# A change to a kernel

A Trainium2 kernel in raw Bass. Each change is traced through the code before it is run; then its result is given, and at the end why.

## The inputs

From the reference program:

~~~python
D_MODEL = 1024
BATCH = 1
SEQ = 1024
DEPTH = 2
N_META = 16
N_A_LAYERS = DEPTH // 2
N_B_LAYERS = DEPTH - N_A_LAYERS
SSM_GROUP = 16
SSM_GROUPS = D_MODEL // SSM_GROUP
SSM_STATE = 64
DT_MIN = 1e-3
DT_MAX = 1e-1
HEAD_DIM = 64
N_Q_HEADS = D_MODEL // HEAD_DIM
N_KV_HEADS = 4
GQA_GROUP = N_Q_HEADS // N_KV_HEADS
KV_DIM = N_KV_HEADS * HEAD_DIM
WINDOW = 128
BLOCK = 128
PAD_FRONT = BLOCK - N_META
NEG = -1e30
N_EXPERT_GROUPS = 4
EXPERTS_PER_GROUP = 8
N_EXPERTS = N_EXPERT_GROUPS * EXPERTS_PER_GROUP
TOP_K = 2
D_EXPERT = D_MODEL // 2
MOE_BLOCK = 128
RMS_EPS = 1e-6
kernel_name = 'yoco_s5_swa_sink_hier_moe'
F32 = jnp.float32
_drawn_inputs = setup_inputs
def setup_inputs(seed: int = 0) -> dict:
    key = jax.random.key(seed)
    ks = iter(jax.random.split(key, 40))
    nrm = lambda shape, s: jax.random.normal(next(ks), shape, F32) * s
    G, P, C = SSM_GROUPS, SSM_STATE, SSM_GROUP
    a_im0 = jnp.pi * jnp.arange(P, dtype=F32)
    return {
        'x': nrm((BATCH, SEQ, D_MODEL), 1.0),
        'meta_tokens': nrm((N_META, D_MODEL), 1.0),
        'norm_mix': 1.0 + nrm((DEPTH, D_MODEL), 0.02),
        'norm_ffn': 1.0 + nrm((DEPTH, D_MODEL), 0.02),
        'norm_kv': 1.0 + nrm((D_MODEL,), 0.02),
        'norm_final': 1.0 + nrm((D_MODEL,), 0.02),
        'ssm_a_re': -0.5 * jnp.exp(nrm((N_A_LAYERS, G, P), 0.05)),
        'ssm_a_im': a_im0 + nrm((N_A_LAYERS, G, P), 0.01),
        'ssm_log_dt': jax.random.uniform(next(ks), (N_A_LAYERS, G), F32,
                                         minval=math.log(DT_MIN), maxval=math.log(DT_MAX)),
        'ssm_b_re': nrm((N_A_LAYERS, G, P, C), (2 * C) ** -0.5),
        'ssm_b_im': nrm((N_A_LAYERS, G, P, C), (2 * C) ** -0.5),
        'ssm_c_re': nrm((N_A_LAYERS, G, C, P), P ** -0.5),
        'ssm_c_im': nrm((N_A_LAYERS, G, C, P), P ** -0.5),
        'ssm_d': nrm((N_A_LAYERS, D_MODEL), 1.0),
        'ssm_w_glu': nrm((N_A_LAYERS, D_MODEL, 2 * D_MODEL), D_MODEL ** -0.5),
        'w_kv': nrm((D_MODEL, 2 * KV_DIM), D_MODEL ** -0.5),
        'b_kv': nrm((2 * KV_DIM,), 0.01),
        'w_q': nrm((N_B_LAYERS, D_MODEL, D_MODEL), D_MODEL ** -0.5),
        'b_q': nrm((N_B_LAYERS, D_MODEL), 0.01),
        'attn_sinks': nrm((N_B_LAYERS, N_Q_HEADS), 1.0),
        'w_o': nrm((N_B_LAYERS, D_MODEL, D_MODEL), D_MODEL ** -0.5),
        'b_o': nrm((N_B_LAYERS, D_MODEL), 0.01),
        'moe_w_grp': nrm((DEPTH, D_MODEL, N_EXPERT_GROUPS), D_MODEL ** -0.5),
        'moe_b_grp': nrm((DEPTH, N_EXPERT_GROUPS), 0.01),
        'moe_w_exp': nrm((DEPTH, D_MODEL, N_EXPERTS), D_MODEL ** -0.5),
        'moe_b_exp': nrm((DEPTH, N_EXPERTS), 0.01),
        'moe_w_gate': nrm((DEPTH, N_EXPERTS, D_MODEL, D_EXPERT), D_MODEL ** -0.5),
        'moe_w_up': nrm((DEPTH, N_EXPERTS, D_MODEL, D_EXPERT), D_MODEL ** -0.5),
        'moe_w_down': nrm((DEPTH, N_EXPERTS, D_EXPERT, D_MODEL), D_EXPERT ** -0.5),
    }
def setup_inputs(seed=0):
    import zlib
    import numpy as np
    out = dict(_drawn_inputs(seed))
    spreads = {}
    factors = {'norm_kv': 3.253,
     'norm_final': 7.325,
     'ssm_a_re': 39.04,
     'b_q': 6.917,
     'attn_sinks': 5.462,
     'b_kv': 6.367,
     'b_o': 5.643}
    for name, (base, spread) in spreads.items():
        noise = np.random.default_rng([zlib.crc32(name.encode()), seed]).standard_normal(out[name].shape)
        drawn = base * np.exp(spread * noise) if base else spread * noise
        out[name] = __import__('jax').numpy.asarray(drawn.astype(out[name].dtype))
    for name, factor in factors.items():
        out[name] = (out[name] * factor).astype(out[name].dtype)
    return out
~~~

## The kernel

This version passes the check below. Parts that the changes do not touch are left out, as marked.

~~~python
import math
from contextlib import ExitStack
import numpy as np
import concourse.bass as bass
from concourse import mybir
F32 = mybir.dt.float32
F32R = mybir.dt.float32r
F16 = mybir.dt.float16
I32 = mybir.dt.int32
U32 = mybir.dt.uint32
ALU = mybir.AluOpType
ACT = mybir.ActivationFunctionType
AX = mybir.AxisListType
D = 1024
# ... lines 15 to 17 left out
P = 128
DC = D // P
XT = SEQ // P
EPS = 1e-6
G = 64
C = 16
S = 64
# ... lines 25 to 37 left out
N_YC = 4
# ... lines 39 to 47 left out
    def sem(name):
        sems.append(nc.alloc_semaphore(name=prefix + name))
        return sems[-1]
# ... lines 51 to 56 left out
def make_identity(nc, pool, ident, sem):
    nc.gpsimd.memset(ident[:], 0.0).then_inc(sem, 1)
# ... lines 59 to 61 left out
def phase_mixer(nc, t):
    NT = XT + 1
# ... lines 64 to 78 left out
    with ExitStack() as ctx:
        def sb(name, shape, dt=F32):
            return ctx.enter_context(nc.sbuf_tensor("mix_" + name, shape, dt))
# ... lines 82 to 86 left out
        sem = semaphore_source(nc, ctx, "mix_")
# ... lines 88 to 123 left out
        HALF = 4 * RW // 2
# ... lines 125 to 139 left out
        ident = sb("ident", [P, P])
# ... lines 141 to 145 left out
        ss = sb("ss", [P, NT])
        rstd = sb("rstd", [P, NT])
# ... lines 148 to 187 left out
        def _(sp):
            for q, src in enumerate((t["ssm_a_re"][0], t["ssm_a_im"][0])):
                sp.dma_start(l_raw[:, q, :], src.rearrange("(j r) p -> j (r p)", r=2)).then_inc(lam_in, 16)
            sp.dma_start(ldt, t["ssm_log_dt"][0].rearrange("(j r) -> j r", r=2)).then_inc(lam_in, 16)
            for x, src in enumerate((t["norm_mix"][0], t["ssm_d"][0])):
                sp.dma_start(gd[:, x, :], src.rearrange("(g c) -> g c", c=C)).then_inc(gd_in, 16)
# ... lines 194 to 196 left out
            for q in range(L):
                sp.dma_start(xs[:, q, :], t["x"][0].rearrange("(n s) d -> s n d", s=L)[L - 1 - q]).then_inc(x_in[q], 16)
                if q == 3:
                    for x, src in enumerate((t["ssm_b_re"][0], t["ssm_b_im"][0])):
                        for r in range(2):
                            sp.dma_start(b_raw[r * S:(r + 1) * S, x],
                                         src.rearrange("(j r) p c -> r p j c", r=2)[r]).then_inc(b_in, 16)
            for x, src in enumerate((t["ssm_c_re"][0], t["ssm_c_im"][0])):
                sp.dma_start(c_raw[:, x], src.rearrange("(a g) c p -> (g c) a p", a=8)).then_inc(c_in, 16)
# ... lines 206 to 225 left out
            for i in range(NT):
                n = tile_rows(i)
                src = t["x"][0, i * P:(i + 1) * P, :] if i < XT else t["meta_tokens"]
                sp.dma_start(h[0:n, i, :], src).then_inc(h_in, 16)
# ... lines 230 to 242 left out
            sp.dma_start(t["gain"][:, :], t["norm_ffn"][0].partition_broadcast(P)).then_inc(gain_in, 16)
            sp.wait_ge(gain_in, 16)
        @block.gpsimd
        def _(pool):
# ... lines 247 to 274 left out
        def _(act):
# ... lines 276 to 283 left out
            nc.scalar.activation(xm_sq, xm, ACT.Square, accum_out=ss[0:N_META, XT:NT]).then_inc(squares_done, 1)
            for q in range(L):
                if q == 4:
# ... lines 287 to 292 left out
                    nc.scalar.mul(xm, xm, rstd[0:N_META, XT:NT]).then_inc(xn_done, 1)
                    norm_inputs(0)
                act.wait_ge(x_in[q], 16)
                nc.scalar.activation(sq[:, q], xs[:, q, :], ACT.Square,
                                     accum_out=ss[:, q:q + 1]).then_inc(squares_done, 1)
# ... lines 298 to 306 left out
            for j in range(J + 1):
                if j == 22:
                    act.wait_ge(pb_done, 1)
                    for o, a, src, sign in ((0, 0, pb_r, 1.0), (0, 1, pb_i, -1.0), (1, 0, pb_i, 1.0), (1, 1, pb_r, 1.0)):
                        nc.scalar.mul(rot[:, o].rearrange("p (e q j) k -> p q e j k", q=2, j=4)[:, a],
                                      src.rearrange("p k (e j) -> p e j k", j=4), sign).then_inc(rot_set, 1)
# ... lines 313 to 386 left out
        def _(dve):
# ... lines 388 to 470 left out
            def powers_of(e, a_r, a_i, o_r, o_i, k0, n, sign, done):
# ... lines 472 to 477 left out
                part = tmp[:, 0:J8 * n * C].rearrange("p (j k c) -> p j k c", k=n, c=C)
# ... lines 479 to 483 left out
                V.tensor_tensor(di, di, part, ALU.add if sign > 0 else ALU.subtract).then_inc(done, 1)
# ... lines 485 to 503 left out
            for i in range(1, BLK):
                prev = st_a[:, i - 1].rearrange("p e a b -> p (e a) b").unsqueeze(1).to_broadcast([P, 2, 2 * J, NBLK])
                link(V.tensor_tensor(pr1, rot[:, :, :, 0:1].to_broadcast([P, 2, 2 * J, NBLK]), prev, ALU.mult))
                halves = pr1.rearrange("p o a b -> p (o a b)").rearrange("p (x q m) -> p x q m", q=2, m=M1)
# ... lines 508 to 513 left out
            for b in range(1, NBLK - 1):
# ... lines 515 to 518 left out
                halves = prc.rearrange("p o a -> p (o a)").rearrange("p (x q j) -> p x q j", q=2, j=4)
# ... lines 520 to 580 left out
        def _(pe):
            T = nc.tensor
            rows = [slice(r * S, (r + 1) * S) for r in range(2)]
# ... lines 584 to 590 left out
            T.transpose(psr[0:C, 1, 0:G], gd[:, 1, :], ident[0:G, 0:G]).then_inc(gd_t, 1)
# ... lines 592 to 641 left out
            for u in range(J8):
# ... lines 643 to 653 left out
                for r in range(2):
                    last = T.matmul(psr[0:C, (2 * u + r) % 4, :].rearrange("p (g m) -> p g m", g=4)[:, :, 0:C],
                                    ident[0:C, 0:C], dd[:, h_groups(2 * u + r), :], start=False, stop=True)
                last.then_inc(h_mm, 1)
            def outputs(u):
# ... lines 659 to 661 left out
                for jj in range(2):
# ... lines 663 to 666 left out
                    for part, ca in enumerate((ca_re, ca_ni)):
                        for r in range(2):
                            last = T.matmul(out[r], ca[rows[r], j, 1:, :].rearrange("p k c -> p (k c)"),
                                            st_n[rows[r], 8 * (u // 2) + 4 * part + j % 4, :], start=False, stop=(part == 1))
                last.then_inc(y_mm, 1)
            def to_chunks(v):
# ... lines 673 to 675 left out
                for s in range(4):
                    last = T.transpose(pst[:, 0, 512 * (v % 2) + P * s:512 * (v % 2) + P * (s + 1)],
                                       z1[:, v % 2, s, 2:NCH], ident[:])
                last.then_inc(a_mm, 1)
            def to_channels(c):
# ... lines 681 to 683 left out
                for s in range(L):
                    for r in range(2):
                        last = T.transpose(pst[:, 1, 512 * r:512 * (r + 1)].rearrange("p (n s) -> p s n", s=L)[:, s],
                                           z_cb[rows[r], s].rearrange("p g c -> p (g c)"), ident[rows[r], rows[r]])
                last.then_inc(b_mm, 1)
            pe.wait_ge(carries_begun, 1)
            for _ in range(30):
                T.matmul(pst[:, 1, 512:512 + P], ident[:], ident[:], start=True, stop=True)
# ... lines 692 to 709 left out
            for c in range(DC):
# ... lines 711 to 718 left out
                if c == 3:
                    pe.wait_ge(zm_set, NU)
                    pe.wait_ge(z_lo_done, 2 * CB)
                    T.transpose(pst[:, 1, 0:P], zm[:].rearrange("p n g -> p (n g)"), ident[:]).then_inc(zm_mm, 1)
# ... lines 723 to 735 left out
N_EXP = N_GRP * E_GRP
# ... lines 737 to 740 left out
DH = 64
# ... lines 742 to 757 left out
def projections(nc, t, sb, sem, ident, mhalf, ss, rstd, ps_x, acc):
    NT = XT + 1
    NC = W_KV + DC
    K0, Q0 = W_KV // 2, W_KV
    h, q_t, k_t, v_sb, gates = t["h"], t["q_t"], t["k_t"], t["v_sb"], t["gates"]
    w_raw, w_hi, w_lo = t["w_raw"], t["w_hi"], t["w_lo"]
    sq = t["gain"]
# ... lines 765 to 771 left out
    x_hi, x_lo = (nc.alloc_sbuf_tensor_at(f"prj_x_{x}", [P, DC, TOK], F32R, offset=x_at + q * 4 * DC * TOK)
                  for q, x in enumerate(("hi", "lo")))
    yc = nc.alloc_sbuf_tensor_at("prj_yc", [P, N_YC, 2, D], F32, offset=t["qkv_at"])
    xn = nc.alloc_sbuf_tensor_at("prj_xn", [P, 2, D], F32, offset=t["qkv_end"])
    yc_in = [sem(f"prj_yc_in{b}") for b in range(N_YC)]
# ... lines 777 to 779 left out
    h_new, squares_done, ss_scaled, rstd_done, xn_done, xt_mm, xt_hi, xt_lo = (
        sem("prj_" + x) for x in ("h_new", "squares_done", "ss_scaled", "rstd_done", "xn_done", "xt_mm", "xt_hi",
# ... lines 782 to 790 left out
    def jobs_to(n):
        return max(k for k, job in enumerate(jobs) if job[0] == (n if n >= K0 else 0)) + 1
# ... lines 793 to 796 left out
    def project_sp(sp):
        for j in range(NT):
            i, n = TILE_ORDER[j], tile_rows(TILE_ORDER[j])
            if j >= N_YC:
                sp.wait_ge(h_new, 2 * (j - N_YC + 1))
            sp.dma_start(yc[0:n, j % N_YC], y_pairs[2 * i * P:2 * (i * P + n), :].rearrange("(p k) d -> p k d", k=2)
                         ).then_inc(yc_in[j % N_YC], 16)
# ... lines 804 to 815 left out
    def project_pool(pool):
        G_ = nc.gpsimd
        for j, i in enumerate(TILE_ORDER):
            n = tile_rows(i)
            pool.wait_ge(squares_done, j + 1)
            G_.tensor_scalar(ss[0:n, i:i + 1], ss[0:n, i:i + 1], 1.0 / D, EPS, ALU.mult, ALU.add).then_inc(ss_scaled, 1)
            pool.wait_ge(ss_scaled, j + 1)
            G_.tensor_tensor(rstd[0:n, i:i + 1], ss[0:n, i:i + 1], mhalf[0:n, :], ALU.pow).then_inc(rstd_done, 1)
# ... lines 824 to 833 left out
    def project_act(act):
        A = nc.scalar
        A.dma_start(bv[:, :], t["b_kv"][KV:].partition_broadcast(P)).then_inc(bias_in, 16)
        A.dma_start(bk[:, :], t["b_kv"][0:KV].rearrange("(c p) -> p c", p=P),
                    allow_slow_non_contiguous=True).then_inc(bias_in, 16)
        A.dma_start(bq[:, :], t["b_q"][0].rearrange("(c p) -> p c", p=P),
                    allow_slow_non_contiguous=True).then_inc(bias_in, 16)
        A.dma_start(g_q[:, :], t["norm_mix"][1].rearrange("(p c) -> p c", c=DC)).then_inc(gain_in, 16)
        def squares(j):
            i, n = TILE_ORDER[j], tile_rows(TILE_ORDER[j])
            act.wait_ge(h_new, 2 * (j + 1))
            if j:
                act.wait_ge(squares_done, j)
            A.activation(sq[0:n, :], h[0:n, i, :], ACT.Square, accum_out=ss[0:n, i:i + 1]).then_inc(squares_done, 1)
        def hi_part(j):
            act.wait_ge(xt_mm, j + 1)
            A.copy(split(x_hi, TILE_ORDER[j]), turned(j)).then_inc(xt_hi, 1)
        def normalize(j):
# ... lines 852 to 855 left out
            A.activation(xn[0:n, j % 2, :], h[0:n, i, :], ACT.Copy, scale=rstd[0:n, i:i + 1]).then_inc(xn_done, 1)
# ... lines 857 to 862 left out
        for n in range(Q0, NC):
            act.wait_ge(gained, n - Q0 + 1)
            A.copy(w_hi[:, n % W_KV], w_raw[:, n % W_KV]).then_inc(w_hi_done, 1)
    def project_dve(dve):
        V = nc.vector
        def combine(j):
            i, n = TILE_ORDER[j], tile_rows(TILE_ORDER[j])
            dve.wait_ge(yc_in[j % N_YC], 16 * (j // N_YC + 1))
            for k in range(2):
                V.scalar_tensor_tensor(h[0:n, i, :], yc[0:n, j % N_YC, k, :], gates[0:n, k, i:i + 1],
                                       h[0:n, i, :], ALU.mult, ALU.add).then_inc(h_new, 1)
                dve.wait_ge(h_new, 2 * j + k + 1)
# ... lines 875 to 882 left out
        def store(k):
# ... lines 884 to 888 left out
            elif n < Q0:
# ... lines 890 to 895 left out
                for r in range(2):
                    rows = slice(r * DH, (r + 1) * DH)
                    for src, col, w in pieces:
                        last = V.tensor_scalar(k_t[rows, 2 * (n - K0) + r, col:col + w], a[rows, src:src + w],
                                               bk[rows, n - K0:n - K0 + 1], None, ALU.add)
# ... lines 901 to 920 left out
    def project_pe(pe):
        T = nc.tensor
        def turn(j):
# ... lines 924 to 927 left out
            for c in range(DC):
                last = T.transpose(ps_x[j % 2][:, c * P:c * P + n],
                                   xn[0:n, j % 2, :].rearrange("p (m c) -> p c m", c=DC)[:, c, :], ident[0:n, 0:n])
            last.then_inc(xt_mm, 1)
        def product(k):
# ... lines 933 to 935 left out
            for c in range(DC):
# ... lines 937 to 944 left out
                for s, (stationary, moving) in enumerate(pairs):
# ... lines 946 to 960 left out
def phase_moe(nc, t, layer, out=None):
    NT = XT + 1 if layer == 0 else XT
    last_layer = out is not None
    KC = DC // 2
    FW = FC // 2
    XTR = 2 * T_ALL // P
# ... lines 967 to 971 left out
    NB = 6
    h = t["h"]
    xn_dram, y_dram = t[f"xn_dram{layer}"], t[f"y_dram{layer}"]
# ... lines 975 to 977 left out
    with ExitStack() as ctx:
        def sb(name, shape, dt=F32):
            return ctx.enter_context(nc.sbuf_tensor(f"moe{layer}_{name}", shape, dt))
        def ps(name, banks):
            return ctx.enter_context(nc.psum_tensor(f"moe{layer}_{name}", [P, banks * 512], F32))
        sem = semaphore_source(nc, ctx, f"moe{layer}_")
        hi, lo = (sb(x, [P, 3, KC * F], F32R) for x in ("hi", "lo"))
        work = sb("work", [P, 5 * D])
        ident = sb("ident", [P, P])
# ... lines 987 to 994 stand in the diff
        ones = sb("ones", [P, P], F16)
        tri = sb("tri", [P, P], F16)
        xn = work[:, 0:XB * D].rearrange("p (b d) -> p b d", b=XB)
        gain = t["gain"]
        xt_r = work[:, 3 * D:5 * D].rearrange("p (b c m) -> p b c m", b=2, c=DC)
        w_rt = sb("w_rt", [P, DC, N_GRP + N_EXP])
        b_rt = sb("b_rt", [N_LG, 1])
        col = {x: sb(x, [P, NT]) for x in ("gmax", "mwg", "pg", "m1", "m2", "e2", "tmpc", "e0")}
        gates = sb("gates", [P, 2, NT]) if last_layer else t["gates"]
# ... lines 1004 to 1030 left out
        after = sb("after", [1, XTR, N_EXP])
# ... lines 1032 to 1040 left out
        xg = sb("xg", [P, D])
# ... lines 1042 to 1047 left out
        ps_r = (ps_xt, ps_y)
        by_tile = ps_ht[:, 0:(NT + 1) * N_EXP].rearrange("p (e i) -> p i e", e=N_EXP)
        ps_lg = (ps_m, ps_g)
        lg = ps_u[:, 0:NT * N_LG].rearrange("p (i n) -> p i n", n=N_LG)
# ... lines 1052 to 1058 left out
        iotas_set, tiles_done, oh_done, slot_mm, rows_ready, list_ready = (
            sem(x) for x in ("iotas_set", "tiles_done", "oh_done", "slot_mm", "rows_ready", "list_ready"))
        raw_in = [sem(f"raw_in{k}") for k in range(6)]
        hi_done, lo_done, w_used = (sem(x) for x in ("hi_done", "lo_done", "w_used"))
        ix_step, xg_in, xt_mm, xt_hi, xt_lo, silu_done, hid_done, ht_mm, ht_hi, ht_lo, y_done, y_out = (
            sem(x) for x in ("ix_step", "xg_in", "xt_mm", "xt_hi", "xt_lo", "silu_done", "hid_done",
                             "ht_mm", "ht_hi", "ht_lo", "y_done", "y_out"))
# ... lines 1066 to 1074 stand in the diff
        slot_parts = [range(6 * b, min(6 * b + 6, 2 * NT)) for b in range(-(-2 * NT // 6))]
        def rows(i):
            return tile_rows(i)
        def lg_buffer(i):
            return i % 3 if i < XT else 3
        block = ctx.enter_context(nc.Block())
        @block.sync
        def _(sp):
            def load(k, expert):
                if k < 4:
                    src = (w_gate, w_up)[k // 2][expert][:, KC * (k % 2):KC * (k % 2 + 1), :]
                else:
                    src = w_down[expert][:, FW * (k - 4):FW * (k - 3), :]
                sp.dma_start(raw[:, k, :].rearrange("p (c f) -> p c f", c=KC if k < 4 else FW),
                             src).then_inc(raw_in[k], 16)
# ... lines 1090 to 1097 left out
            for i in range(NT):
                sp.wait_ge(xn_done, i + 1)
                sp.dma_start(xn_dram[i * P:i * P + rows(i), :], xn[0:rows(i), i % XB, :]).then_inc(xn_out[i % XB], 16)
                if i < NB:
# ... lines 1102 to 1106 left out
            n_q = sp.value_load(n_more[0:1, 0:1], min_val=0, max_val=XTR) + N_EXP
            def load_of(k, tile, number):
                expert = sp.value_load(tile_exp[0:1, bass.ds(tile, 1)], min_val=0, max_val=N_EXP - 1)
                for i, kk in enumerate(k):
                    sp.wait_ge(lo_done, number + (i - NB + 1))
                    sp.wait_ge(list_ready, 2)
                    src_e = bass.ds(expert, 1)
                    if kk < 4:
                        src = (w_gate, w_up)[kk // 2][src_e][:, :, KC * (kk % 2):KC * (kk % 2 + 1), :]
                    else:
                        src = w_down[src_e][:, :, FW * (kk - 4):FW * (kk - 3), :]
                    sp.dma_start(raw[:, kk, :].rearrange("p (c f) -> p c f", c=KC if kk < 4 else FW),
                                 src.rearrange("o p c f -> (o p) c f")).then_inc(raw_in[kk], 16)
            with sp.Fori(2, n_q) as e:
                load_of(range(4), e, e * 6)
                load_of(range(4, 6), e - 1, e * 6 + 4)
            last_expert = sp.value_load(tile_exp[0:1, bass.ds(n_q - 1, 1)], min_val=0, max_val=N_EXP - 1)
            for k in range(2):
                sp.wait_ge(lo_done, n_q * 6 + (k - 5))
# ... lines 1126 to 1129 left out
            if last_layer:
                sp.dma_start(gain[:, :], t["norm_final"].partition_broadcast(P)).then_inc(gain_in, 16)
            else:
                sp.dma_start(g_kv[:, :], t["norm_kv"].rearrange("(p c) -> p c", c=DC)).then_inc(wkv_in, 16)
                sp.wait_ge(lo_done, n_q * 6 + (-2))
                for n in range(W_KV):
                    sp.dma_start(t["w_raw"][:, n], kv_columns(t, n)).then_inc(wkv_in, 16)
            sp.wait_ge(y_free, n_q + 1)
            if not last_layer:
# ... lines 1139 to 1148 stand in the diff
                    sp.dma_start(out[0, i * P:(i + 1) * P, :], h[:, i, :]).then_inc(out_done, 16)
                sp.wait_ge(out_done, 16 * NT)
            for b in range(XB):
                sp.wait_ge(xn_out[b], 16 * ((NT + XB - 1 - b) // XB))
        @block.gpsimd
        def _(pool):
# ... lines 1155 to 1157 left out
            make_identity(nc, pool, ident, ident_step)
# ... lines 1159 to 1167 left out
            def iota(dst, pattern, base, mult):
                n = int(np.prod([c for _, c in pattern]))
# ... lines 1170 to 1194 left out
            for i in range(NT):
                pool.wait_ge(squares_done, i + 1)
                s_i, r_i = ss[0:rows(i), i:i + 1], rstd[0:rows(i), i:i + 1]
                link(G_.tensor_scalar(s_i, s_i, 1.0 / D, EPS, ALU.mult, ALU.add))
                G_.tensor_tensor(r_i, s_i, mhalf[0:rows(i), :], ALU.pow).then_inc(rstd_done, 1)
# ... lines 1200 to 1209 left out
            def gather(tile, step):
                column(gi, idx_in, tile, step)
                G_.indirect_dma_start(xg[:, :], None, xn_dram[:, :],
                                      bass.IndirectOffsetOnAxis(gi[:, :].bitcast(U32), 0),
                                      bounds_check=last_x, oob_is_err=False).then_inc(xg_in, 16)
            def scatter(tile, step):
                column(si, idx_out, tile, step)
                G_.indirect_dma_start(y_dram[:, :], bass.IndirectOffsetOnAxis(si[:, :].bitcast(U32), 0),
# ... lines 1218 to 1223 left out
            n_q = pool.value_load(n_more[0:1, 0:1], min_val=0, max_val=XTR) + N_EXP
# ... lines 1225 to 1227 left out
            with pool.Fori(1, n_q - 2) as e:
                pool.wait_ge(xt_mm, e + 2)
                gather(e + 2, e * 2 + 2)
                pool.wait_ge(y_done, e)
                scatter(e - 1, e * 2 + 3)
            for last in range(3):
                pool.wait_ge(y_done, n_q + (last - 2))
                scatter(n_q + (last - 3), n_q * 2 + (last - 2))
            if last_layer:
                for i in range(NT):
                    pool.wait_ge(fin_sq, i + 1)
                    s_i, r_i = ss[:, i:i + 1], rstd[:, i:i + 1]
# ... lines 1240 to 1244 left out
        def _(act):
            A = nc.scalar
            def squares(i):
                if i:
                    act.wait_ge(squares_done, i)
                A.activation(xg[0:rows(i)], h[0:rows(i), i, :], ACT.Square,
                             accum_out=ss[0:rows(i), i:i + 1]).then_inc(squares_done, 1)
            squares(0)
            for i in range(NT):
# ... lines 1254 to 1258 left out
                n = rows(i)
                A.copy(xt_r[:, i % 2, :, 0:n],
                       ps_r[i % 2].rearrange("p (c m) -> p c m", c=DC)[:, :, 0:n]).then_inc(xt_cp_r, 1)
                if i in EARLY:
                    k = EARLY.index(i)
                    act.wait_ge(raw_in[k], 16)
                    A.copy(hi[:, first_pieces(k) % 3, :], raw[:, k, :]).then_inc(hi_done, 3 if k == 0 else 1)
            act.wait_ge(exp_ready, 1)
            A.activation(eg[:, :, :], eg[:, :, :], ACT.Exp).then_inc(exp_done, 1)
            act.wait_ge(exp_ready, 2)
            A.activation(col["e2"][:, :], col["e2"][:, :], ACT.Exp).then_inc(exp_done, 1)
            act.wait_ge(list_ready, 2)
            n_q = act.value_load(n_more[0:1, 0:1], min_val=0, max_val=XTR) + N_EXP
            def split_hi(number, k, loads):
                act.wait_ge(raw_in[k], loads)
                act.wait_ge(w_used, number - 2)
                A.copy(hi[:, slot(number, k), :], raw[:, k, :]).then_inc(hi_done, 1)
            def slot(number, k):
                return number % 3 if isinstance(number, int) else k % 3
            def x_hi_part(e):
                act.wait_ge(xt_mm, e + 1)
                A.copy(x_hi[:, :, :].rearrange("p c m -> p (c m)"), ps_xt[:, :]).then_inc(xt_hi, 1)
            def silu_of(e):
                act.wait_ge(w_used, 4 if isinstance(e, int) and e == 0 else e * 6 + 2)
                A.activation(silu[:, :], ps_g[:, :], ACT.Silu).then_inc(silu_done, 1)
            def hidden_hi_part(e):
                act.wait_ge(ht_mm, e + 1)
                A.copy(h_hi[:, :, :].rearrange("p c m -> p (c m)"), ps_ht[:, :]).then_inc(ht_hi, 1)
            def store_y(e, used):
                act.wait_ge(w_used, used)
                act.wait_ge(y_free, e + 1)
                A.copy(y[:, :], ps_y[:, :]).then_inc(y_done, 1)
# ... lines 1291 to 1297 left out
            with act.Fori(1, n_q - 1) as e:
# ... lines 1299 to 1308 left out
            split_hi(n_q * 6 - 3, 3, n_q * 16)
            split_hi(n_q * 6 - 2, 4, n_q * 16 - 16)
            act.wait_ge(hid_done, n_q - 1)
            silu_of(n_q - 1)
            split_hi(n_q * 6 - 1, 5, n_q * 16 - 16)
            for k in range(2):
                act.wait_ge(raw_in[k], n_q * 16 + 16)
                act.wait_ge(w_used, n_q * 6 + k - 2)
                A.copy(hi[:, k, :], raw[:, k, :]).then_inc(hi_done, 1)
            hidden_hi_part(n_q - 1)
            store_y(n_q - 2, n_q * 6)
            if not last_layer:
                for n in range(W_KV):
                    act.wait_ge(gained, n + 1)
                    A.copy(t["w_hi"][:, n], t["w_raw"][:, n]).then_inc(wkv_hi, 1)
# ... lines 1324 to 1333 stand in the diff
        def _(dve):
            V = nc.vector
            n_dve = [0]
            def link(ins):
                ins.then_inc(dve_step, 1)
                n_dve[0] += 1
                dve.wait_ge(dve_step, n_dve[0])
# ... lines 1341 to 1344 left out
            def logits(i):
# ... lines 1346 to 1348 left out
                V.tensor_scalar(lg_t[:, lg_buffer(i), 0:rows(i)], ps_lg[i % 2][0:N_LG, 0:rows(i)], b_rt[:, 0:1], None,
# ... lines 1350 to 1355 left out
            for i in range(NT):
                n = rows(i)
# ... lines 1358 to 1361 left out
                V.scalar_tensor_tensor(xn[0:n, i % XB, :], h[0:n, i, :], rstd[0:n, i:i + 1], gain[0:n, :],
# ... lines 1363 to 1365 left out
                if i - 1 in EARLY:
                    first_lo(EARLY.index(i - 1))
            if NT - 1 in EARLY:
                first_lo(EARLY.index(NT - 1))
# ... lines 1370 to 1406 left out
            link(V.tensor_tensor_scan(cum[:, :, :].rearrange("p e i -> p (e i)"),
                                      rst[:, :, :].rearrange("p e i -> p (e i)"),
                                      ps_ht[:, 0:(NT + 1) * N_EXP], 0.0, ALU.mult, ALU.add))
# ... lines 1410 to 1413 left out
            V.tensor_tensor(pack[:, :, :], ps_m[:, 0:NT * N_EXP].rearrange("p (i e) -> p i e", e=N_EXP),
# ... lines 1415 to 1447 left out
            table = ps_g[:, 0:TILES]
# ... lines 1449 to 1460 left out
            link(V.tensor_tensor(gates[:, 0, :], col["pg"][:, :], col["tmpc"][:, :], ALU.mult))
            link(V.tensor_tensor(gates[:, 1, :], gates[:, 0, :], col["e2"][:, :], ALU.mult))
            dve.wait_ge(list_ready, 2)
            n_q = dve.value_load(n_more[0:1, 0:1], min_val=0, max_val=XTR) + N_EXP
# ... lines 1465 to 1468 left out
            def x_lo_part(e):
                dve.wait_ge(xt_hi, e + 1)
                V.tensor_tensor(x_lo[:, :, :].rearrange("p c m -> p (c m)"), ps_xt[:, :],
                                x_hi[:, :, :].bitcast(F32).rearrange("p c m -> p (c m)"),
                                ALU.subtract).then_inc(xt_lo, 1)
            def hidden(e):
                dve.wait_ge(silu_done, e + 1)
                dve.wait_ge(w_used, 6 if isinstance(e, int) and e == 0 else e * 6 + 4)
                V.tensor_tensor(hid[:, :], ps_u[:, :], silu[:, :], ALU.mult).then_inc(hid_done, 1)
            def hidden_lo_part(e):
                dve.wait_ge(ht_hi, e + 1)
                V.tensor_tensor(h_lo[:, :, :].rearrange("p c m -> p (c m)"), ps_ht[:, :],
# ... lines 1481 to 1489 left out
            with dve.Fori(1, n_q - 1) as e:
# ... lines 1491 to 1498 left out
            for k in (3, 4, 5):
                split_lo(n_q * 6 - 6 + k, k, k % 3)
            dve.wait_ge(ht_mm, n_q - 1)
            hidden(n_q - 1)
            for k in range(2):
                split_lo(n_q * 6 + k, k, k)
            hidden_lo_part(n_q - 1)
            if not last_layer:
# ... lines 1507 to 1509 left out
                                    ALU.mult).then_inc(gained, 1)
                for n in range(W_KV):
                    dve.wait_ge(wkv_hi, n + 1)
                    V.tensor_tensor(t["w_lo"][:, n], t["w_raw"][:, n], t["w_hi"][:, n].bitcast(F32),
                                    ALU.subtract).then_inc(wkv_lo, 1)
                project_dve(dve)
            def final_scale(i):
# ... lines 1517 to 1532 stand in the diff
                    final_scale(i)
        @block.tensor
        def _(pe):
            T = nc.tensor
            pe.wait_ge(ident_step, 2)
            pe.wait_ge(rt_in, 32)
            def tile_logits(i):
                n = rows(i)
# ... lines 1541 to 1547 left out
            def turn_logits(i):
                pe.wait_ge(lg_biased, i + 1)
                T.transpose(lg[:, i, :], lg_t[:, lg_buffer(i), :], ident[0:N_LG, 0:N_LG]).then_inc(lg_done, 1)
            for i in range(NT):
                n = rows(i)
# ... lines 1553 to 1555 left out
                for c in range(DC):
                    last = T.transpose(ps_r[i % 2][:, c * P:c * P + n],
                                       xn[0:n, i % XB, :].rearrange("p (m c) -> p c m", c=DC)[:, c, :],
                                       ident[0:n, 0:n])
# ... lines 1560 to 1569 left out
            for k in range(2):
                pe.wait_ge(mask_ready, k + 1)
                for i0, i1, n in ((0, XT, P),) + (((XT, NT, N_META),) if NT > XT else ()):
                    m = msk[0:n, k, i0 * N_EXP:i1 * N_EXP]
                    first, final = k == 0 and i0 == 0, k == 1 and i1 == NT
                    T.matmul(ps_m[:, i0 * N_EXP:i1 * N_EXP], tri[0:n, :], m, start=first, stop=final)
# ... lines 1576 to 1579 left out
            for b, ms in enumerate(slot_parts):
                pe.wait_ge(oh_done, b + 1)
                for m in ms:
                    last = T.matmul(ps_g[:, 0:TILES], oh_slot[:, m, :], oh_tile[:, m, :],
# ... lines 1584 to 1586 left out
            n_q = pe.value_load(n_more[0:1, 0:1], min_val=0, max_val=XTR) + N_EXP
            def transpose_x(e):
                pe.wait_ge(xg_in, e * 16 + 16)
                for c in range(DC):
                    last = T.transpose(ps_xt[:, c * P:(c + 1) * P],
                                       xg[:, :].rearrange("p (m c) -> p c m", c=DC)[:, c, :], ident[:])
                last.then_inc(xt_mm, 1)
            def transpose_hidden(e):
                pe.wait_ge(hid_done, e + 1)
                for c in range(FC):
                    last = T.transpose(ps_ht[:, c * P:(c + 1) * P],
                                       hid[:, :].rearrange("p (m c) -> p c m", c=FC)[:, c, :], ident[:])
# ... lines 1599 to 1603 left out
            def gate_up(e, number, slots):
                pe.wait_ge(xt_lo, e + 1)
                for k in range(4):
                    pe.wait_ge(lo_done, number(k) + 1)
                    dst = ps_g if k < 2 else ps_u
# ... lines 1609 to 1614 left out
            def down(e, number, slots=(1, 2)):
                pe.wait_ge(ht_lo, e + 1)
                for k in range(2):
                    pe.wait_ge(lo_done, number(k) + 1)
                    s = slots[k]
                    for c in range(FW):
                        cc = FW * k + c
                        for half in range(2):
                            w = slice(c * D + 512 * half, c * D + 512 * half + 512)
                            last = products(ps_y[:, 512 * half:512 * half + 512], h_hi[:, cc, :], h_lo[:, cc, :],
# ... lines 1625 to 1630 left out
            with pe.Fori(1, n_q - 1) as e:
                gate_up(e, lambda k: e * 6 + k, [k % 3 for k in range(4)])
                transpose_x(e + 1)
                down(e - 1, lambda k: e * 6 + 4 + k)
                transpose_hidden(e)
            gate_up(n_q - 1, lambda k: n_q * 6 - 6 + k, [k % 3 for k in range(4)])
            down(n_q - 2, lambda k: n_q * 6 - 2 + k)
            transpose_hidden(n_q - 1)
            pe.wait_ge(y_done, n_q - 1)
            down(n_q - 1, lambda k: n_q * 6 + k, slots=(0, 1))
# ... lines 1641 to 1646 stand in the diff
    SPLITS = {0: (0,), 1: (1,), 2: (2,), 3: (3,), 4: (4,), 5: (5,), 6: (6,), 7: (7,), 8: (8, 9), 9: (10,), 10: (11,),
              11: (12,), 12: (13,), 13: (14,), 14: (15,)}
    HEAD = 1 + P + N_META
    SECOND = HEAD + N_META
    ROW = SECOND + HEAD + P
    NS = XT * DC
    h, q_t, k_t, v_sb = t["h"], t["q_t"], t["k_t"], t["v_sb"]
    with ExitStack() as ctx:
        def sb(name, shape, dt=F32):
            return ctx.enter_context(nc.sbuf_tensor("att_" + name, shape, dt))
        def ps(name, shape):
            return ctx.enter_context(nc.psum_tensor("att_" + name, shape, F32))
        sem = semaphore_source(nc, ctx, "att_")
        ident = sb("ident", [P, P])
# ... lines 1661 to 1676 left out
        ps_s = ps("ps_s", [P, 4, 512])
        ps_t = ps("ps_t", [P, 2, 512])
        ps_o = ps("ps_o", [P, 512])
        ps_y = ps("ps_y", [P, 512])
# ... lines 1681 to 1701 left out
        def y_bank(i, half):
            return ps_s[:, 0, :] if (i, half) == (XT - 1, 1) else ps_y[:, :]
        block = ctx.enter_context(nc.Block())
        @block.sync
        def _(sp):
# ... lines 1707 to 1713 left out
            sp.dma_start(t["gain"][:, :], t["norm_ffn"][1].partition_broadcast(P)).then_inc(gain_in, 16)
            sp.wait_ge(gain_in, 16)
        @block.gpsimd
        def _(pool):
            make_identity(nc, pool, ident, ident_step)
# ... lines 1719 to 1734 left out
        def _(act):
            A = nc.scalar
            def copy_prev(s):
# ... lines 1738 to 1741 left out
                A.copy(window(sm, s), banks(s)[:, :, prev:prev + P]).then_inc(prev_set, 1)
            def exps(s):
# ... lines 1744 to 1746 left out
                for r in range(2):
                    A.activation(head(pr, s, r), head(sm, s, r), ACT.Exp, bias=nm[:, s % 2, r:r + 1],
                                 accum_out=rs[:, s % 2, r:r + 1]).then_inc(exp_done, 1)
            def copy_weights(s):
# ... lines 1751 to 1753 left out
                A.copy(pt[:, s % 2, 0:2 * P], ps_t[:, s % 2, 0:2 * P]).then_inc(wt_set, 1)
                A.copy(pt[0:3 * N_META, s % 2, 2 * P:], ps_t[0:3 * N_META, s % 2, 2 * P:3 * P]).then_inc(pt_done, 1)
            def o_hi_part(s):
# ... lines 1757 to 1760 left out
                A.copy(o_hi[:, i % 2, c, :], ps_o[:, 0:P]).then_inc(o_hi_done, 1)
            for s in range(NS):
# ... lines 1763 to 1769 left out
                for k in SPLITS[s] if s in SPLITS else ():
                    act.wait_ge(w_in[k % 4], 16 * (k // 4 + 1))
                    A.copy(wo_hi[:, k % DC, k // DC * HALF:(k // DC + 1) * HALF], raw[:, k % 4, :]).then_inc(w_hi_done, 1)
# ... lines 1773 to 1776 left out
        def _(dve):
# ... lines 1778 to 1823 left out
            for s in range(NS):
# ... lines 1825 to 1836 left out
                for k in SPLITS[s] if s in SPLITS else ():
                    dve.wait_ge(w_hi_done, k + 1)
                    part = slice(k // DC * HALF, (k // DC + 1) * HALF)
                    V.tensor_tensor(wo_lo[:, k % DC, part], raw[:, k % 4, :], wo_hi[:, k % DC, part].bitcast(F32),
# ... lines 1841 to 1852 left out
        def _(pe):
            T = nc.tensor
            def scores(s):
# ... lines 1856 to 1859 left out
                halves = [slice(r * DH, (r + 1) * DH) for r in range(H2)]
                lo, w = key_run(i)[0], width(s)
                for out, rows in zip(outs, halves):
                    last = T.matmul(out[:, 0:w], q_t[rows, c, i * P:(i + 1) * P], k_t[rows, c // 2, lo:lo + w],
                                    start=True, stop=True)
                last.then_inc(sc_mm, 1)
            def transpose_weights(s):
# ... lines 1867 to 1869 left out
                for r in range(H2):
                    T.transpose(ps_t[:, s % 2, r * P:(r + 1) * P], window(pr, s)[:, r, :], ident[:])
                if s == 0:
                    pe.wait_ge(zeros_set, 1)
                T.transpose(ps_t[0:3 * N_META, s % 2, 2 * P:3 * P], meta_part(pr, s), ident[:]).then_inc(pt_mm, 1)
            def outputs(s):
# ... lines 1876 to 1881 left out
                vc = slice((c // 2) * DH, (c // 2 + 1) * DH)
                outs = [ps_o[r * DH:(r + 1) * DH, 0:P] for r in range(H2)]
                for r, v in enumerate((v_sb[0:N_META, XT, vc], v_meta[2 * N_META:, vc])):
# ... lines 1885 to 1908 left out
            def spare_products(n):
                for _ in range(n):
                    T.matmul(ps_y[:, 0:P], ident[:], ident[:], start=True, stop=True)
# ... lines 1912 to 1931 left out
def program(nc, arrays):
# ... lines 1933 to 1938 left out
    with ExitStack() as ctx:
        t["h_at"] = -(-nc.sbuf_base // 32) * 32
        t["h"] = ctx.enter_context(nc.sbuf_tensor("h", [P, XT + 1, D], F32))
        t["gain"] = ctx.enter_context(nc.sbuf_tensor("gain", [P, D], F32))
        phase_mixer(nc, t)
        t["gates"] = ctx.enter_context(nc.sbuf_tensor("gates", [P, 2, XT + 1], F32))
# ... lines 1945 to 1953 left out
        with ExitStack() as att:
            att.enter_context(nc.sbuf_tensor("qkv", [P, (t["qkv_end"] - t["qkv_at"]) // 4], F32))
# ... lines 1956 to 1965 left out
~~~

## The check

Each version is built for the chip and then run in the instruction-level simulator with its race detector on. The run must end, and the outputs must be finite and agree with the reference within bounds. A version can fail by a data race, a semaphore race, a deadlock, NaN or inf, wrong values, a read of memory that it has not written, or a refusal by the build. The simulator fills memory that was never written with NaN and refuses most reads of bytes that still belong to an earlier tile.

## Change 1, to the kernel above

~~~diff
--- before.py
+++ after.py
@@ -987,8 +987,8 @@
         mhalf = sb("mhalf", [P, 1])
         ss = sb("ss", [P, NT])
         rstd = sb("rstd", [P, NT])
-        ps_g, ps_u, ps_ht, ps_m = ps("ps_g", 1), ps("ps_u", 1), ps("ps_ht", 1), ps("ps_m", 1)
-        ps_y, ps_xt = ps("ps_y", 2), ps("ps_xt", 2)
+        ps_gu, ps_hm, ps_y, ps_xt = (ps(x, 2) for x in ("ps_gu", "ps_hm", "ps_y", "ps_xt"))
+        ps_g, ps_u, ps_ht, ps_m = (x[:, 512 * q:512 * (q + 1)] for x in (ps_gu, ps_hm) for q in range(2))
         if not last_layer:
             project_sp, project_pool, project_act, project_dve, project_pe = projections(
                 nc, t, sb, sem, ident, mhalf, ss, rstd, (ps_xt, ps_y), (ps_g, ps_u, ps_ht, ps_m))
@@ -1066,9 +1066,18 @@
         if last_layer:
             yc_in = [sem(f"yc_in{b}") for b in range(NB)]
         wkv_in, gained, wkv_hi, wkv_lo = (sem(x) for x in ("wkv_in", "gained", "wkv_hi", "wkv_lo"))
+        diag_set, tail_sum = sem("diag_set"), sem("tail_sum")
         y_free, h_new, fin_sq, fin_rstd, fin_done, out_done = (
             sem(x) for x in ("y_free", "h_new", "fin_sq", "fin_rstd", "fin_done", "out_done"))
         yc = raw[:, :, :].rearrange("p k (c d) -> p k c d", c=2)
+        ON_PE = (1, 3, 5) if last_layer else ()
+        diag = sb("diag", [P, 2 * len(ON_PE), P]) if last_layer else None
+        sums = dict(zip(ON_PE, (ps_xt, ps_gu, ps_hm)))
+        on_dve = [i for i in range(NT) if i not in ON_PE]
+        def summed(i):
+            return (tail_sum, ON_PE.index(i) + 1) if i in ON_PE else (h_new, 2 * (on_dve.index(i) + 1))
+        def pairs_in(i):
+            return yc_in[i % NB], 16 * (i // NB + 1) + (16 if i % NB == 0 else 0)
         EARLY = (5, 6, 7)
         def first_pieces(k):
             return 2 + k
@@ -1139,10 +1148,10 @@
                 project_sp(sp)
             for i in range(NT if last_layer else 0):
                 if i >= NB:
-                    sp.wait_ge(h_new, 2 * (i - NB + 1))
-                sp.dma_start(yc[0:rows(i), i % NB],
-                             y_dram[2 * i * P:2 * (i * P + rows(i)), :].rearrange("(p k) d -> p k d", k=2)
-                             ).then_inc(yc_in[i % NB], 16)
+                    sp.wait_ge(*summed(i - NB))
+                src = y_dram[2 * i * P:2 * (i + 1) * P, :].rearrange("(p k) d -> p k d", k=2)
+                for part in (slice(0, 1), slice(1, 2)) if i == 0 else (slice(0, 2),):
+                    sp.dma_start(yc[:, i % NB, part, :], src[:, part, :]).then_inc(yc_in[i % NB], 16)
             if last_layer:
                 for i in range(NT):
                     sp.wait_ge(fin_done, i + 1)
@@ -1324,10 +1333,10 @@
             store_y(n_q - 1, n_q * 6 + 2)
             if last_layer:
                 for i in range(NT):
-                    act.wait_ge(h_new, 2 * (i + 1))
+                    act.wait_ge(*summed(i))
                     if i:
                         act.wait_ge(fin_sq, i)
-                    A.activation(xg[:, :], h[:, i, :], ACT.Square, accum_out=ss[:, i:i + 1]).then_inc(fin_sq, 1)
+                    A.activation(xg[:, :], sums[i][:, :] if i in sums else h[:, i, :], ACT.Square, accum_out=ss[:, i:i + 1]).then_inc(fin_sq, 1)
             else:
                 project_act(act)
         @block.vector
@@ -1517,16 +1526,21 @@
                 if i == 0:
                     dve.wait_ge(gain_in, 16)
                 dve.wait_ge(fin_rstd, i + 1)
-                V.scalar_tensor_tensor(h[:, i, :], h[:, i, :], rstd[:, i:i + 1], gain[:, :], ALU.mult,
-                                       ALU.mult).then_inc(fin_done, 1)
+                V.scalar_tensor_tensor(h[:, i, :], sums[i][:, :] if i in sums else h[:, i, :], rstd[:, i:i + 1],
+                                       gain[:, :], ALU.mult, ALU.mult).then_inc(fin_done, 1)
+            if last_layer:
+                for q, i in enumerate(ON_PE):
+                    for k in range(2):
+                        V.tensor_scalar(diag[:, 2 * q + k, :], ident[:], gates[:, k, i:i + 1], None,
+                                        ALU.mult).then_inc(diag_set, 1)
             for i in range(NT if last_layer else 0):
-                n = rows(i)
-                dve.wait_ge(yc_in[i % NB], 16 * (i // NB + 1))
-                for k in range(2):
-                    V.scalar_tensor_tensor(h[0:n, i, :], yc[0:n, i % NB, k, :], gates[0:n, k, i:i + 1],
-                                           h[0:n, i, :], ALU.mult, ALU.add).then_inc(h_new, 1)
-                    dve.wait_ge(h_new, 2 * i + k + 1)
-                if last_layer and i >= 2:
+                for k in range(2 if i in on_dve else 0):
+                    ready, count = pairs_in(i)
+                    dve.wait_ge(ready, 16 * (k + 1) if i == 0 else count)
+                    V.scalar_tensor_tensor(h[:, i, :], yc[:, i % NB, k, :], gates[:, k, i:i + 1],
+                                           h[:, i, :], ALU.mult, ALU.add).then_inc(h_new, 1)
+                    dve.wait_ge(h_new, 2 * on_dve.index(i) + k + 1)
+                if i >= 2:
                     final_scale(i - 2)
             if last_layer:
                 for i in range(NT - 2, NT):
@@ -1641,6 +1655,22 @@
             if not last_layer:
                 pe.wait_ge(wkv_lo, W_KV)
                 project_pe(pe)
+            halves = [slice(512 * q, 512 * (q + 1)) for q in range(2)]
+            for i in ON_PE:
+                for part in halves:
+                    T.matmul(sums[i][:, part], ident[:], h[:, i, part], start=True, stop=False)
+            if last_layer:
+                pe.wait_ge(y_done, n_q)
+                for _ in range(40):
+                    T.matmul(ps_y[:, 0:P], ident[:], ident[:], start=True, stop=True)
+                pe.wait_ge(diag_set, 2 * len(ON_PE))
+            for q, i in enumerate(ON_PE):
+                pe.wait_ge(*pairs_in(i))
+                for k in range(2):
+                    for part in halves:
+                        last = T.matmul(sums[i][:, part], diag[:, 2 * q + k, :], yc[:, i % NB, k, part],
+                                        start=False, stop=(k == 1))
+                last.then_inc(tail_sum, 1)
 def phase_attend(nc, t):
     H2 = 2
     HALF = D // 2
~~~

### Trace

1. The diff by hunk.
 - PSUM: `ps_g, ps_u, ps_ht, ps_m` become 512-column halves of the two-bank tensors `ps_gu` and `ps_hm`. The total stays at 8 banks.
 - Setup: new semaphores `diag_set` and `tail_sum`; `diag` [128, 6, 128]; `sums` maps tiles 1, 3, 5 to `ps_xt`, `ps_gu`, `ps_hm`; helpers `summed` and `pairs_in`.
 - SP: the slot-reuse wait goes through `summed`. Tile 0 is loaded by two DMAs, one per `k`.
 - ACT: the final Square waits on `summed(i)` and reads PSUM for tiles 1, 3, 5.
 - DVE: `final_scale` may read PSUM, `diag` is built, and only tiles 0, 2, 4, 6, 7 are summed on DVE.
 - PE: identity products of `h`, 40 spare products into `ps_y`, then gated products and `tail_sum`.

2. PSUM naming. The generator runs `for x in (ps_gu, ps_hm) for q in range(2)`, so the order is gu bank 0, gu bank 1, hm bank 0, hm bank 1, which matches `ps_g, ps_u, ps_ht, ps_m`. Later uses such as `ps_ht[:, 0:(NT + 1) * N_EXP].rearrange(...)` are slices of a slice. Each 512-column part is exactly one bank, so the old one-bank outputs keep their own banks. This closes.

3. `h_new` counts. With NT = 8, `on_dve` = [0, 2, 4, 6, 7]. DVE waits `2 * on_dve.index(i) + k + 1`: tile 0 gives 1, 2; tile 4 gives 5, 6; tile 7 gives 9, 10. `summed(7)` is (h_new, 10) and `summed(2)` is (h_new, 4). The ten increments all come from DVE, each followed by a wait. This closes.

4. `tail_sum` counts. It rises once each for tiles 1, 3, 5, and `summed` asks for 1, 2, 3. The increment sits on the tile's last matmul, and the Trainium skill's tensor engine page has MATMULs complete in program order, so one increment covers all products of the tile. This closes.

5. `yc_in` totals. Slot 0 gets 16 + 16 from tile 0 and 16 from tile 6, 48 in all. `pairs_in(6)` is 16 * 2 + 16 = 48. Slot 1 gets tile 1 (16) and tile 7 (32); `pairs_in(7)` = 32. Slots 2 to 5 get one DMA each and their waits ask for 16. The totals agree.

6. The intermediate count in slot 0. SP runs, for i = 0 and with no wait between:
 `for part in (slice(0, 1), slice(1, 2)) if i == 0 else (slice(0, 2),):`
 `sp.dma_start(yc[:, i % NB, part, :], src[:, part, :]).then_inc(yc_in[i % NB], 16)`
 Both DMAs add to `yc_in[0]`. DVE runs `dve.wait_ge(ready, 16 * (k + 1) if i == 0 else count)`, so k = 0 waits for 16 and then reads `yc[:, 0, 0, :]`.
 Question: does 16 mean that the first DMA landed? `yc_in[0]` starts at 0 and no other DMA touches it before tile 6's load, which waits for `h_new` >= 2. Each DMA covers 128 partitions, so 16 engines each post +1. Ten increments of the first DMA plus six of the second also make 16. The Trainium skill's DMA page describes exactly this: two DMAs in flight on one semaphore let a later DMA's early engine completions fill the count, and stale partitions were observed. It also says that completion is not FIFO per issuing engine, so the shared SP queue supplies no order. No second wait protects k = 0. The wait can be met by different increments, and this stays open as a fault. The k = 1 wait asks for 32, the total of both, and is sound.

7. Reuse of slots. Tile 6 overwrites slot 0 after `h_new` >= 2, when DVE has read both halves of tile 0, which needed 32. Tile 7 overwrites slot 1 after `tail_sum` >= 1, when PE has read it. Other tiles use fresh slots behind `sp.wait_ge(y_free, n_q + 1)`. This closes.

8. PE writes into old banks. The identity products start before the `y_done` wait.
 - `ps_xt`: its last readers are the hi and lo parts of expert tile n_q - 1; `pe.wait_ge(xt_lo, e + 1)` in the last `gate_up` covers them, as the lo part itself waited on `xt_hi`.
 - `ps_gu`: Silu and `hidden` for n_q - 1 precede `hid_done`, awaited in `transpose_hidden`.
 - `ps_hm`: `ht_lo` is awaited in the last `down`; `ps_m` was read in routing, far earlier.
 - `ps_y`: the spare products come after `pe.wait_ge(y_done, n_q)`, after ACT's last copy.
 These close.

9. Accumulation. Each bank gets one `start=True` product over all 128 partitions and then two `start=False` products, with no other group opening there in between. The value is h + gate0·y0 + gate1·y1, as `diag` holds ident times a gate column. ident, h and diag are F32; raw, read uncast beside `hi[...].bitcast(F32)`, is taken as F32. This closes.

10. `diag`. DVE issues six `tensor_scalar` writes, each incrementing `diag_set`; PE waits for 6 before the first use. `gates` was written under `link`, whose wait follows each write. `ident` was awaited by PE long before, and DVE has waited on PE results since. Growth is 3072 bytes per partition; the left-out allocations prevent a total.

11. PSUM reads. ACT's Square reads [128, 1024] over two banks, and the Trainium skill's advanced page allows several banks in one read. `final_scale` has one PSUM tensor input and `gain` in SBUF, within the one-PSUM-input limit. It follows `fin_rstd`, which follows `fin_sq`, so ACT and DVE do not overlap on those banks. Its write to `h[:, i, :]` also follows PE's read through the same chain.

12. Progress. PE's products for tile 1 need only `diag_set` and slot 1; `diag` precedes DVE's tile loop. SP's load of tile 7 needs tile 1's sum, while DVE at i = 3 needs `fin_rstd` 2, which follows tile 1's sum. No cycle appears.

13. Weighing. The only open place is step 6. The shared semaphore is ambiguous at 16 on every schedule, since the two loads are issued back to back. The consequence is a read of `yc[:, 0, 0, :]` that may precede its data, but the root is a wait that mixed increments can meet. What tempers this is a detector that might treat same-queue DMAs as completing in order, which the Trainium skill contradicts. The forecast is a semaphore race on `yc_in[0]`.

Verdict before the run: it fails with a semaphore race (chance of passing: 17 in 100).

### Result

The version failed with a semaphore race.

~~~text
SemaphoreRace: DVE (I-11339) waits for semaphore $150 moe1_yc_in0 >= 16, which can be met by SP (I-10548) (incremented it to 16) and also by SP (I-10549) (incremented it to 32): on hardware the wait may pass after either.
~~~

## Trying a fix

Step 6 found this fault: DVE's wait for 16 on `moe1_yc_in0` at k = 0 is the one named, and SP (I-10548) and SP (I-10549) are tile 0's two loads. The first half needs its own semaphore; `pairs_in` must then drop its extra 16.

~~~diff
--- before.py
+++ after.py
@@ -1066,4 +1066,5 @@
         if last_layer:
             yc_in = [sem(f"yc_in{b}") for b in range(NB)]
+            half_in = sem("half_in")
         wkv_in, gained, wkv_hi, wkv_lo = (sem(x) for x in ("wkv_in", "gained", "wkv_hi", "wkv_lo"))
         diag_set, tail_sum = sem("diag_set"), sem("tail_sum")
@@ -1078,5 +1079,5 @@
             return (tail_sum, ON_PE.index(i) + 1) if i in ON_PE else (h_new, 2 * (on_dve.index(i) + 1))
         def pairs_in(i):
-            return yc_in[i % NB], 16 * (i // NB + 1) + (16 if i % NB == 0 else 0)
+            return yc_in[i % NB], 16 * (i // NB + 1)
         EARLY = (5, 6, 7)
         def first_pieces(k):
@@ -1152,5 +1153,6 @@
                 src = y_dram[2 * i * P:2 * (i + 1) * P, :].rearrange("(p k) d -> p k d", k=2)
                 for part in (slice(0, 1), slice(1, 2)) if i == 0 else (slice(0, 2),):
-                    sp.dma_start(yc[:, i % NB, part, :], src[:, part, :]).then_inc(yc_in[i % NB], 16)
+                    sp.dma_start(yc[:, i % NB, part, :], src[:, part, :]).then_inc(
+                        half_in if part.stop == 1 else yc_in[i % NB], 16)
             if last_layer:
                 for i in range(NT):
@@ -1536,6 +1538,5 @@
             for i in range(NT if last_layer else 0):
                 for k in range(2 if i in on_dve else 0):
-                    ready, count = pairs_in(i)
-                    dve.wait_ge(ready, 16 * (k + 1) if i == 0 else count)
+                    dve.wait_ge(*((half_in, 16) if i == 0 and k == 0 else pairs_in(i)))
                     V.scalar_tensor_tensor(h[:, i, :], yc[:, i % NB, k, :], gates[:, k, i:i + 1],
                                            h[:, i, :], ALU.mult, ALU.add).then_inc(h_new, 1)
~~~

Only the first half's load raises `half_in`, so 16 there is unambiguous. `yc_in[0]` gets 16 from the second half and 16 from tile 6, whose load follows `h_new` >= 2 and so DVE's wait for the first 16; `pairs_in(6)` is 32. The other slots keep their counts. The cost is one more semaphore in the last layer. What remains is a fault behind the first message, perhaps in the PSUM sums, but their printed waits close. Chance of passing: 88 in 100.

The patched version passed the check.

The check found no further fault behind the first message; the run was made in the simulator, not on a chip. The patch cures the fault: 16 on `half_in` can come only from the first half's load, and 16 on `yc_in[0]` only from the second's. Tile 0's two loads are still issued back to back and DVE still starts on the first half alone, so nothing of the change is given up.

## Why change 1 failed

The deciding rule is from the Trainium skill's DMA page: a semaphore counts the completions of up to 16 engines, so increments of two DMAs in flight can mix, and completion is not FIFO per issuing engine. Before the change one load filled a tile's slot, and the slot's next load waited on `h_new`, so each count belonged to one load.

A chip could be harmed too: that page reports stale partitions on trn2 from this pattern. For this kernel on a chip: not run.

The trace in hindsight. The forecast was right, and step 6 decided it. The count of 48 for slot 0, the `h_new` values up to 10 and the `tail_sum` values 1 to 3 recount correctly for the changed version; in the patched version slot 0 totals 32. The result settles step 13's doubt whether the detector would treat these two loads of one queue as completing in order: it does not. Step 10 formed no space total because allocations are left out, and step 9 took `raw` as F32 from its use; the patched version keeps both the `diag` allocation and those products, and passes.

To carry over. When a wait asks for fewer than all the increments that reach its semaphore, check that each increment it does not count is ordered after the wait or after the increments that it counts. Two loads issued back to back on one semaphore meet neither condition, so the count of the first identifies neither DMA.
